# A change to a kernel

A Trainium2 kernel in raw Bass. Each change is traced through the code before it is run; then its result is given, and at the end why.

## The inputs

From the reference program:

~~~python
D_MODEL = 1024
BATCH = 1
SEQ = 512
DEPTH = 2
GRID_W = 64
CTX_LEN = 256
N_MIXERS = 2
N_ATTN_LAYERS = (DEPTH + N_MIXERS - 1) // N_MIXERS
N_RET_LAYERS = DEPTH // N_MIXERS
HEAD_DIM = 64
N_HEADS = D_MODEL // HEAD_DIM
N_KV_HEADS = N_HEADS // 4
GQA_GROUP = N_HEADS // N_KV_HEADS
WINDOW = 128
ATTN_BLOCK = 128
ATTN_PROJ = (N_HEADS + 2 * N_KV_HEADS) * HEAD_DIM
RET_HEADS = D_MODEL // 256
RET_QK_DIM = D_MODEL // RET_HEADS
RET_V_DIM = 2 * D_MODEL // RET_HEADS
RET_VWIDTH = 2 * D_MODEL
RET_CHUNK = 128
RET_PROJ = 2 * D_MODEL + 2 * RET_VWIDTH
D_FF = -(-8 * D_MODEL // (3 * 256)) * 256
ROPE_BASE = 10000.0
EPS = 1e-6
NEG_INF = -1e30
HY_WIDTH = D_MODEL // 4
HY_GROUPS = 4
ATT_WIDTH = D_MODEL // 2
ATT_HEADS = 4
ATT_HEAD_DIM = ATT_WIDTH // (2 * ATT_HEADS)
POOL_WINDOWS = (2, 4, 8, 16)
POOL_WIDTH = D_MODEL - HY_WIDTH - ATT_WIDTH
POOL_GROUP = POOL_WIDTH // len(POOL_WINDOWS)
IN_WIDTH = 3 * HY_WIDTH + 3 * ATT_WIDTH + POOL_WIDTH
ROPE_THETA = 500000.0
def setup_inputs(seed=0):
    out = dict(first_inputs(seed))
    for name, value in second_inputs(seed + 1).items():
        if name != "x":
            out[name + "_2"] = value
    return out
def setup_inputs(seed=0):
    import zlib
    import numpy as np
    out = dict(_drawn_inputs(seed))
    spreads = {}
    factors = {'norm1_g': 4.291,
     'norm2_g': 4.164,
     'attn_q_norm': 8.0,
     'attn_k_norm': 8.0,
     'attn_sink': 8.0,
     'ret_gn_g': 6.874,
     'hy_conv_b_2': 3.981,
     'hy_fb1_2': 5.807,
     'hy_freq1_2': 5.002,
     'hy_fb2_2': 4.341,
     'hy_freq2_2': 5.056,
     'att_lq1_2': 8.0,
     'att_lk1_2': 4.78,
     'att_lk2_2': 9.41,
     'att_subln_g_2': 3.531,
     'pool_b_2': 7.455,
     'pool_scale_2': 3.926,
     'moe_bgc_2': 5.582,
     'moe_bgf_2': 28.236,
     'ple_bg_2': 27.55,
     'att_lq2_2': 3.278}
    for name, (base, spread) in spreads.items():
        noise = np.random.default_rng([zlib.crc32(name.encode()), seed]).standard_normal(out[name].shape)
        drawn = base * np.exp(spread * noise) if base else spread * noise
        out[name] = jnp.asarray(drawn.astype(out[name].dtype))
    for name, factor in factors.items():
        out[name] = (out[name] * factor).astype(out[name].dtype)
    return out
~~~

## The kernel

This version passes the check below. Parts that the changes do not touch are left out, as marked.

~~~python
import itertools
import math
from contextlib import ExitStack
import numpy as np
import concourse.bass as bass
from concourse import mybir
from concourse.alu_op_type import AluOpType as ALU
F32 = mybir.dt.float32
F32R = mybir.dt.float32r
ACT = mybir.ActivationFunctionType
AX = mybir.AxisListType
P = 128
D = 1024
S = 512
# ... lines 15 to 20 left out
ROWS = 32
NUNIT = (2 * S + 16 * (ROWS - 1)) // ROWS
NQ = -(-NUNIT // 4)
EW = 6144
PLACES = (14336, 31400, 39680, 6144, 24576)
# ... lines 26 to 28 left out
MAGIC = 12582912.0
# ... lines 30 to 53 left out
UNITS = _plan()
# ... lines 55 to 62 left out
class Nothing:
    def then_inc(self, sem, by):
        return self
NOTHING = Nothing()
class Engine:
    def __init__(self, e):
        self.e, self.met, self.at = e, {}, ()
    def wait_ge(self, sem, value):
        if self.met.get(sem.name, 0) < value:
            self.met[sem.name] = value
            if self.e is not None:
                self.e.wait_ge(sem, value)
    def matmul(self, o, w, x, first, last):
        return NOTHING if self.e is None else self.e.matmul(o, w, x, start=first, stop=last)
# ... lines 77 to 80 left out
    def tensor_copy(self, *a):
        return NOTHING if self.e is None else self.e.tensor_copy(*a)
# ... lines 83 to 86 left out
    def scalar_tensor_tensor(self, *a):
        return NOTHING if self.e is None else self.e.scalar_tensor_tensor(*a)
# ... lines 89 to 96 left out
    def memset(self, o, v):
        return NOTHING if self.e is None else self.e.memset(o, v)
    def stream_shuffle(self, o, x, mask):
        return NOTHING if self.e is None else self.e.stream_shuffle(o, x, mask)
    def dma_start(self, o, i):
        return NOTHING if self.e is None else self.e.dma_start(o, i)
    def dma_if(self, used, o, i):
        return NOTHING if self.e is None else self.e.dma_start(o, i, cond=used)
    def indirect_dma_start(self, *a):
        return NOTHING if self.e is None else self.e.indirect_dma_start(*a)
    def registers(self, name, x, n, high):
        if self.e is None:
            return [0] * n
        regs = [self.e.alloc_register(f"{name}{z}") for z in range(n)]
        self.e.reg_load(regs if n > 1 else regs[0], x)
        return [self.e.snap(r, min_val=0, max_val=h) for r, h in zip(regs, high)]
    def wait_count(self, sem, value):
        if self.e is not None:
            self.e.wait_ge(sem, value)
    def value_load(self, x, low, high):
        return 0 if self.e is None else self.e.value_load(x, min_val=low, max_val=high)
class Signal:
    def __init__(self, sem):
        self.sem, self.n, self.table, self.sure = sem, 0, {}, False
    def restart(self):
        self.n, self.sure = 0, True
    def done(self, *events, by=1):
        self.n += by
        for event in events:
            self.table[event] = self.n
        return self.sem, by
    def mark(self, event):
        self.table[event] = self.n
    def at(self, event):
        return self.sem, self.value(event)
    def value(self, event):
        return self.table[event] if self.sure else self.table.get(event, 0)
    def now(self):
        return self.sem, self.n
class Ring:
    def __init__(self, aps):
        self.aps, self.n, self.place, self.back, self.before = aps, 0, {}, {}, ()
# ... lines 139 to 144 left out
    def of(self, name):
        return self.aps[self.place.get(name, 0) % len(self.aps)]
# ... lines 147 to 149 left out
    def give(self, name, *counts):
        self.back[self.place.get(name, -1)] = counts
    def behind(self, name, q):
        return self.back.get(self.place[name] + 1 + q - len(self.aps), ())
def build(nc, io, out):
    ctx = ExitStack()
    with ctx:
        def sb(name, shape, dt=F32):
            return ctx.enter_context(nc.sbuf_tensor(name, shape, dt))
        signals, rings = [], []
        def signal(name):
            signals.append(Signal(ctx.enter_context(nc.semaphore(name))))
            return signals[-1]
# ... lines 163 to 165 left out
        XF = sb("XF", [P, NX])
        rt_at = nc.sbuf_base
        xf_at = rt_at - 4 * NX
        RT = sb("RT", [P, NR], F32R)
        RTX = nc.alloc_sbuf_tensor_at("RTX", [P, NR], F32, offset=rt_at)
        RTF = RT[:, :].bitcast(F32)
        bf_at = nc.sbuf_base
        BF = sb("BF", [P, NB])
        BFR = nc.alloc_sbuf_tensor_at("BFR", [P, NB], F32R, offset=bf_at)
        RAW = sb("RAW", [P, 2, UB * P])
        WH = sb("WH", [P, 3, UB * P], F32R)
        WL = sb("WL", [P, 3, UB * P], F32R)
        ALL = nc.alloc_sbuf_tensor_at("ALL", [P, (nc.sbuf_base - xf_at) // 4], F32, offset=xf_at)
        PRM = sb("PRM", [P, NPRM])
        IDT = sb("IDT", [P, P])
        MEAN = {n: sb(f"MEAN{n}", [P, P]) for n in (128, 512, 1024)}
        BD64 = sb("BD64", [P, P])
        SM = sb("SM", [P, 1100])
        SCR = sb("SCR", [P, 9, 512])
# ... lines 185 to 196 stand in the diff
        class Pair:
            def __init__(self, at, tiles, n):
                def view(t, a):
                    return t[:, a:a + tiles * n].rearrange("p (k t) -> p k t", k=tiles)
# ... lines 201 to 208 left out
        pe_done, act_done, dve_done, pool_done = (signal("s_" + n) for n in ("pe", "act", "dve", "pool"))
        prm_in, x_in, zero_out, placed, result_out = (signal(n) for n in ("l_prm", "l_x", "l_zero", "l_sc", "l_out"))
        const_in = {n: signal("l_" + n) for n in ("c_a", "c_f", "c_m", "pt0", "pt1")}
        xb_in, ob_out = ([signal(f"{n}{z}") for z in range(2)] for n in ("l_xb", "l_ob"))
# ... lines 213 to 219 stand in the diff
            a = small[0]
            small[0] += n
            assert small[0] <= 488
            return SM[:, a:a + n]
# ... lines 224 to 229 left out
        class Weights:
            def __init__(self):
                n = len(UNITS)
                self.raw_aps = [RAW[:, i, :] for i in range(2)]
                self.raw_in = [signal(f"l_w{i}") for i in range(2)]
                self.parts = [(WH[:, i, :], WL[:, i, :]) for i in range(3)] + [
                    (RT[:, a:a + 1024], RT[:, a + 1024:a + 2048]) for a in (13312, 15360, 16384)]
                self.plain = [name in ("dft", "idft") for name, i in UNITS]
                self.raw, self.part, self.raw_before, self.part_before = [], [], [], []
                turn, held = [0, 0], {}
                for u, (name, i) in enumerate(UNITS):
# ... lines 241 to 243 left out
                    self.raw_before.append(held.get(("r", r)))
                    held[("r", r)] = u
# ... lines 246 to 255 left out
                    self.part_before.append(held.get(("p", p)))
                    if p is not None:
                        held[("p", p)] = u
                    if name.startswith("wout"):
                        held[("p", 3)] = u
                    if name.startswith("ple"):
                        held[("p", 4)] = u
                    if name == "ff0":
                        held[("p", 5)] = u
# ... lines 265 to 269 left out
            def left_at(self, u):
                p, b = self.part_before[u], self.raw_before[u]
                return max(0 if p is None else pe_done.value(("unit", p)),
                           pe_done.value(("unit", b)) if b is not None and self.plain[b] else 0,
                           pe_done.value(("eo", 0, NQ - 1, 1)) if UNITS[u][0] == "win1" else 0)
# ... lines 275 to 277 left out
        def load_unit(sp, u):
            name, i = UNITS[u]
            r, b = W.raw[u], W.raw_before[u]
            if b is not None:
                sp.wait_ge(*(pe_done.at(("unit", b)) if W.plain[b] else W.lo_done(b)))
            if (name, i) in (("win1", 0), ("win1", 1)):
                sp.wait_ge(*pe_done.at(("eo", 0, NQ - 1, 1)))
            sp.dma_start(W.raw_aps[r], io[name][i]).then_inc(*W.raw_in[r].done(("raw", u), by=16))
        def hi_upto(act, event, last=len(UNITS)):
            while W.high < len(UNITS):
                u = W.high
                if u > last or W.left_at(u) > pe_done.value(event):
# ... lines 290 to 294 left out
                if W.part_before[u] is not None:
                    act.wait_ge(*pe_done.at(("unit", W.part_before[u])))
                act.wait_ge(*W.raw_in[W.raw[u]].at(("raw", u)))
                act.activation(hi, W.raw_aps[W.raw[u]], ACT.Copy).then_inc(*act_done.done(("hi", u)))
        def lo_upto(pool, event, last=len(UNITS)):
            while W.next_low < len(UNITS):
# ... lines 301 to 304 left out
                if u > last or W.left_at(u) > pe_done.value(event):
# ... lines 306 to 319 left out
        def next_block(pe):
            if W.b == UB:
                W.unit, W.b = next_unit(pe), 0
# ... lines 323 to 327 left out
        def act_constants(act, name, place, at, event):
            src = io[name]
            act.dma_start(BF[:, at:at + src.shape[1]], src).then_inc(*const_in[place].done(event, by=16))
        def take_bank(pe, name, n=512):
            o = bank.take(name)[:, 0:n]
            for count in bank.empty(name):
                pe.wait_ge(*count)
            return o
# ... lines 336 to 353 left out
        def pe_project_pair(pe, keys, parts, ready):
# ... lines 355 to 357 left out
            for i, k in itertools.product(range(len(parts)), range(8)):
                j = parts[i][0]
                for z, key in enumerate(keys):
                    if i == k == 0:
                        us.append((next_unit(pe), W.u))
                    unit, u = us[z]
# ... lines 364 to 388 left out
        def three(pe, o, w, x, first, last, events=()):
# ... lines 390 to 528 left out
        def ada_row(b):
            row = (BF[:, 12288:12800], SCR[:, 8, :], RTX[:, 11264:11776])[b // 2]
# ... lines 531 to 543 left out
        def sp_ada(sp, a, b):
            for m in range(a, b):
                if m >= 40:
                    sp.wait_ge(*pe_done.at(("ada", m - 8)))
                elif m >= 32:
                    sp.wait_ge(*pe_done.at(("q", 7, 1)))
                elif m >= 19:
                    sp.wait_ge(*pe_done.at(("ada", m - 3)))
                elif m >= 12:
                    sp.wait_ge(*pe_done.at(("ada", m - 12)))
                sp.dma_start(ada_slot(m), io["ada0"][m]).then_inc(*ada_in[m % 12].done(("ada", m), by=16))
        def sp_ada1(sp, m):
            sp.wait_ge(*(dve_done.at(("ada1", m - 6)) if m >= 6 else dve_done.at("attention over")))
            sp.dma_start(RING1[m % 6], io["ada1"][m]).then_inc(*ada_in[m % 6].done(("ada1", m), by=16))
# ... lines 558 to 563 left out
        def pe_ada(pe):
            pe.wait_ge(*prm_in.at("all"))
# ... lines 566 to 585 left out
        def act_start(act):
            act.dma_start(PRM[:, :], io["prm"]).then_inc(*prm_in.done(by=16))
            act.dma_start(IDT[:, :], io["ident"]).then_inc(*prm_in.done("all", by=16))
            act.dma_start(XF[:, :], io["xt"]).then_inc(*x_in.done("x", by=16))
            act.wait_ge(*prm_in.at("all"))
# ... lines 591 to 594 left out
            act.activation(IDR[:, :], IDT[:, :], ACT.Copy).then_inc(*act_done.done("idr"))
# ... lines 596 to 626 left out
        def dve_ada(dve):
# ... lines 628 to 638 left out
            dve.wait_ge(*prm_in.at("all"))
# ... lines 640 to 1025 left out
        def act_att(act):
# ... lines 1027 to 1029 left out
            act.activation(ONER, SM[:, 960:1088], ACT.Copy).then_inc(*act_done.done("masks"))
# ... lines 1031 to 1117 left out
        def dve_att(dve):
            dve.memset(SM[:, 960:1088], 1.0).then_inc(*dve_done.done())
# ... lines 1120 to 1202 left out
        def pool_diagonals(pool, g, blk):
# ... lines 1204 to 1209 left out
            pool.tensor_tensor(DG[blk % 2].rearrange("p (h q) -> p h q", h=4), eye,
                               dmax[:, c:c + 4].unsqueeze(2).to_broadcast([P, 4, P]), ALU.mult).then_inc(
                *pool_done.done(("dg", g, blk)))
        def pool_sink(pool, g, blk):
# ... lines 1214 to 1219 left out
            pool.tensor_tensor(ESD[n % 2].rearrange("p (h q) -> p h q", h=4), eye,
                               es[:, c:c + 4].unsqueeze(2).to_broadcast([P, 4, P]), ALU.mult).then_inc(
# ... lines 1222 to 1319 left out
        def act_zero_rows(act, n):
            if n == 0:
                act.wait_ge(*dve_done.at("zero"))
            if n < NQ:
                for z in range(2):
                    act.dma_start(HD[n * P:n * P + P, 512 * z:512 * z + 512], ZERO).then_inc(*zero_out.done("all", by=16))
# ... lines 1326 to 1510 left out
            def own():
                dve.wait_ge(*dve_done.now())
# ... lines 1513 to 1610 left out
        def pool_ret(pool):
            rms_pool(pool, "ret", XP, "ff0")
            for h in range(4):
# ... lines 1614 to 1624 left out
                for half in range(2):
                    for tl in range(6):
                        lo_upto(pool, ("rv", h, half, tl))
                    if half == 0:
                        pool.wait_ge(*act_done.at(("M1", h)))
                        pool.tensor_tensor(M1[:, 384:512], M1[:, 384:512], IDT[:, :], ALU.add).then_inc(*pool_done.done())
# ... lines 1631 to 1738 left out
        def pe_mix(pe, i):
# ... lines 1740 to 1759 left out
            for c in range(2):
                for k in range(4):
                    o = take_bank(pe, ("vkT", i, c, k))
                    pe.wait_ge(*dve_done.at(("vT", i)))
                    pe.transpose(o[:, 0:P], vT[:, c, k * P:k * P + P], IDT[:, :]).then_inc(*pe_done.done(("vkT", i, c, k)))
# ... lines 1765 to 1800 left out
        def pe_forward(pe, i, n, a):
# ... lines 1802 to 1816 left out
            if a:
                t.then_inc(*pe_done.done(("ft", i, m, cs), *([("unit", at)] if cs else [])))
        def pe_back(pe, i, z):
# ... lines 1820 to 1826 left out
            t.then_inc(*pe_done.done(("unit", W.u), ("back", i, z)))
# ... lines 1828 to 1833 left out
        def pe_attention2(pe, i):
            def first(*banks):
# ... lines 1836 to 1913 left out
        def act_mix(act, i):
            act.wait_ge(*const_in["c_a"].at(("c_2", i)))
            act.activation(WG[:, 0, :], wg, ACT.Copy).then_inc(*act_done.done(("wg", i)))
            act.wait_ge(*zero_out.at("all"))
# ... lines 1918 to 1998 left out
            act.dma_start(LTB, io["c_m"]).then_inc(*const_in["c_m"].done(("c_m", i), by=16))
            act.wait_ge(*pe_done.at(("aT", i, 3, 3)))
            for z in range(2):
                act.dma_start(PTS[z], io[f"pt{i}"][:, z, :]).then_inc(*const_in[f"pt{z}"].done(("pt", i), by=16))
# ... lines 2003 to 2050 left out
        def dve_mix(dve, i):
            lam = 0.8 - 0.6 * math.exp(-0.3 * i)
            def own():
                dve.wait_ge(*dve_done.now())
# ... lines 2055 to 2151 left out
            for m in range(8):
                dve.wait_ge(*pe_done.at(("wo", i, m, 0)))
# ... lines 2154 to 2156 left out
            def own():
                dve.wait_ge(*dve_done.now())
# ... lines 2159 to 2181 left out
            def own():
                dve.wait_ge(*dve_done.now())
# ... lines 2184 to 2195 left out
        def dve_hidden(dve, i, z):
            a, k = HID[z]
            fb, fr = pc(("fb1", "fb2")[z], i)[0:64, :], pc(("fr1", "fr2")[z], i)[0:64, :]
            def own():
                dve.wait_ge(*dve_done.now())
# ... lines 2201 to 2204 left out
            dve.tensor_scalar(k, a, 1.0 / (2 * math.pi), MAGIC, ALU.mult, ALU.add).then_inc(*dve_done.done())
            own()
            dve.tensor_scalar(k, k, -MAGIC, None, ALU.add).then_inc(*dve_done.done())
# ... lines 2208 to 2221 left out
            def own():
                dve.wait_ge(*dve_done.now())
# ... lines 2224 to 2260 left out
        def pool_rot(pool, i, m, last=len(UNITS)):
# ... lines 2262 to 2268 left out
        def pool_mix(pool, i):
# ... lines 2270 to 2314 left out
            for m in range(8):
                lo_upto(pool, ("wo", i, m, 0))
# ... lines 2317 to 2321 left out
        LGT = SM[:, 512:592].rearrange("p (a c) -> p a c", a=4)
        def region(a, n):
            return SM[:, a + 128:a + 128 + n]
        gmx, oh, gw = region(464, 4), region(468, 16), region(484, 4)
        fs, e16 = region(488, 16), region(504, 16)
        m1, m2, a1, a2 = region(584, 4), region(588, 4), region(592, 16), region(608, 16)
        w1, w2, nf = region(688, 4), region(692, 4), region(696, 4)
# ... lines 2329 to 2334 stand in the diff
            return z.rearrange("p (a c) -> p a c", a=4)
        def pe_embed(pe, i, m):
            if m:
                pe_project(pe, ("eg", i, m), 8, XO, h_pair)
            pe_project(pe, ("ep", i, m), 2, XO, lambda k, j: PT.pair(k), lambda k, j: [pool_done.at(("pt", i, k))])
        def act_embed(act, i, m):
# ... lines 2341 to 2348 left out
            hi_upto(act, ("ep", i, m, 0))
        def dve_embed(dve, i, m):
            s = sig_ring.of(("sg", i, m))
            dve.wait_ge(*act_done.at(("sg", i, m)))
            dve.wait_ge(*pe_done.at(("ep", i, m, 0)))
            dve.tensor_tensor(s, bank.of(("ep", i, m, 0)), s, ALU.mult).then_inc(*dve_done.done())
            bank.give(("ep", i, m, 0), dve_done.now())
            dve.wait_ge(*dve_done.now())
            dve_plus_alpha_h(dve, m, s, None, ("x", ("ln2", i), m))
            sig_ring.give(("sg", i, m), dve_done.now())
        def pool_embed(pool, i, m):
            lo_upto(pool, ("eg", i, m, 0))
            lo_upto(pool, ("ep", i, m, 0))
        def pe_route(pe, i):
            s = ("ln1", i)
            o = take_bank(pe, ("lg", i))
            pe.wait_ge(*pool_done.at(("wg", i)))
            gate = take_bank(pe, ("eg", i, 0, 0))
# ... lines 2367 to 2373 left out
            o = take_bank(pe, ("lgT", i))
            pe.wait_ge(*act_done.at(("lg", i)))
            for tl in range(4):
                t = pe.transpose(o[:, 20 * tl:20 * tl + 20], LGS[0:20, tl * P:tl * P + P], IDT[0:20, 0:20])
                if tl < 2:
                    t.then_inc(*(in_free, out_free)[tl].done(("first", i)))
# ... lines 2380 to 2382 left out
            o = take_bank(pe, ("pl", i))
            pe.wait_ge(*const_in["c_m"].at(("c_m", i)))
            pe.wait_ge(*dve_done.at(("tot", i)))
            pe.matmul(o[:, 0:64], LTB[:, 0:128], QQ, True, False)
            pe.matmul(o[:, 0:64], MEAN[128][:, :], CM, False, True)
            pe.matmul(o[:, 64:80], MEAN[128][:, :], TOT, True, True).then_inc(*pe_done.done(("pl", i)))
            for tl in range(4):
                for z in range(2):
                    o = take_bank(pe, ("tk", i, tl, z))
                    for q in range(4):
                        k = 4 * z + q
                        pe.matmul(o[:, q * P:q * P + P], HS[0].hi[:, k, tl * P:tl * P + P], IDR[:, :], True, False)
# ... lines 2395 to 2400 stand in the diff
            pe_done.mark(("h used", s))
            pe_turn_block(pe, i, 0)
            pe_turn_block(pe, i, 1)
        def act_route(act, i):
# ... lines 2405 to 2431 left out
        def dve_route(dve, i):
            def own():
                dve.wait_ge(*dve_done.now())
            def tt(o, a, b, op, *events):
                dve.tensor_tensor(o, a, b, op).then_inc(*dve_done.done(*events))
            def ts(o, a, c1, c2, op1, op2, *events):
                if op2 is None:
                    dve.tensor_scalar(o, a, c1, None, op1).then_inc(*dve_done.done(*events))
                else:
                    dve.tensor_scalar(o, a, c1, c2, op1, op2).then_inc(*dve_done.done(*events))
            def first_max(dst, src, mxv):
                dve.reduce_max(mxv, src).then_inc(*dve_done.done())
                own()
                tt(v4(dst), src, mxv.unsqueeze(2).to_broadcast([P, 4, 4]), ALU.is_equal)
                own()
                ts(nf, v4(dst)[:, :, 0], -1.0, 1.0, ALU.mult, ALU.add)
# ... lines 2448 to 2461 left out
            tt(v4(e16), LGT[:, :, 0:4], gmx.unsqueeze(2).to_broadcast([P, 4, 4]), ALU.subtract, ("e16", i))
# ... lines 2463 to 2467 left out
            for g in range(4):
                sel = v4(oh)[:, :, g].unsqueeze(2).to_broadcast([P, 4, 4])
# ... lines 2470 to 2480 left out
            ts(w1, w2, 1.0, None, ALU.add, None)
# ... lines 2482 to 2488 left out
            for src, dst in ((a1, M1s), (a2, M2s)):
                for g in range(4):
                    sel = v4(oh)[:, :, g].unsqueeze(2).to_broadcast([P, 4, 4])
                    tt(dst.rearrange("p (a g c) -> p a g c", a=4, g=4)[:, :, g, :], v4(src), sel, ALU.mult)
            own()
            tt(QQ, M1s, M2s, ALU.add)
            dve.memset(CM[:, 0:16], 0.0).then_inc(*dve_done.done())
            own()
            for z in range(1, 5):
                tt(CM[:, 16 * z:16 * z + 16] if z < 4 else TOT, CM[:, 16 * z - 16:16 * z], QQ[:, 16 * z - 16:16 * z], ALU.add,
# ... lines 2499 to 2507 left out
            ts(NBL, o[:, 64:80], 0.12109375, MAGIC / 4, ALU.add, ALU.add)
            own()
            ts(ZZ[0][:, 8:24], NBL, -MAGIC / 4, None, ALU.add, None)
            own()
            for n, z in enumerate((1, 2, 4, 8)):
# ... lines 2513 to 2515 left out
            tt(v4(QQ), v4(o[:, 0:64]), ZZ[0][:, 7:23].unsqueeze(1).to_broadcast([P, 4, 16]), ALU.add)
            bank.give(("pl", i), dve_done.now())
            own()
            for z, M in enumerate((M1s, M2s)):
                tt(M, M, QQ, ALU.mult)
# ... lines 2521 to 2523 left out
            ts(PLACE[:, :], pos, float(P), None, ALU.mult, None, ("pos", i))
# ... lines 2525 to 2529 left out
            size, some, ranks = CM[:, 0:16], CM[:, 16:32], (CM[:, 32:56], QQ[:, 0:24])
            before, after = M1s[:, 0:48].rearrange("p (a e) -> p a e", a=3), M2s[:, 0:32].rearrange("p (a e) -> p a e", a=2)
            found, held = QQ[:, 24:27], QQ[:, 27:29]
# ... lines 2533 to 2535 left out
            tt(size, upto, sums, ALU.subtract)
            own()
            ts(some, size, 0.0, None, ALU.is_gt, None)
            ts(ranks[0][:, 8:24], size, 0.0, None, ALU.is_gt, None)
            ts(before[:, 0, :], upto, UNIT, None, ALU.is_le, None)
# ... lines 2541 to 2543 left out
            for n, z in enumerate((1, 2, 4, 8)):
# ... lines 2545 to 2547 left out
            dve.reduce_sum(found, before).then_inc(*dve_done.done())
            ts(ranks[1][:, 0:1], ranks[0][:, 23:24], -1.0, None, ALU.add, None)
            own()
            tt(found[:, 1:2], found[:, 1:2], ranks[1][:, 0:1], ALU.min)
            own()
            ts(after[:, 0, :], ranks[0][:, 7:23], found[:, 1:2], -float(len(PLACES)), ALU.subtract, ALU.is_le)
            dve.scalar_tensor_tensor(after[:, 1, :], TURN, found[:, 1:2], AWAY, ALU.is_le, ALU.mult).then_inc(*dve_done.done())
            own()
            tt(after[:, 0, :], after[:, 0, :], size, ALU.mult)
            own()
# ... lines 2558 to 2572 stand in the diff
                pool.wait_ge(*act_done.at(("pt", i, z)))
                pool.tensor_tensor(PT.lo[:, z, :], PTS[z], PT.hf[:, z, :], ALU.subtract).then_inc(*pool_done.done(("pt", i, z)))
            for m in range(4):
                pool_embed(pool, i, m)
            pool.wait_ge(*dve_done.at(("pos", i)))
            pool.wait_ge(*zero_out.at("all"))
            for tl in range(4):
                pool.wait_ge(*dve_done.at(("tk", i, tl)))
                pool.wait_ge(*act_done.at(("tk", i, tl)))
                for z in range(2):
                    rows = bass.IndirectOffsetOnAxis(PLACE[:, 4 * z + tl:4 * z + tl + 1], 0)
# ... lines 2584 to 2590 stand in the diff
        HV = [flat[:, 3072 + 256 * z:3328 + 256 * z] for z in range(2)]
        OB = [RTX[:, 6144 + 1024 * z:7168 + 1024 * z] for z in range(2)]
# ... lines 2593 to 2620 stand in the diff
        def copies(n, u):
            return COPIES[STEPS.index((n, u)) % 2]
        def wait_copy(eng, i, n, u):
            if u in (0, 4):
                eng.wait_ge(*unit_in[n][u // 4].at((i, n, u // 4)))
            before = step_before(n, u)
            eng.wait_ge(*pe_done.at(("step", i) + before if before else ("ep", i, 7, 0)))
        def act_copy(act, i, n, u):
            wait_copy(act, i, n, u)
            act.activation(copies(n, u)[2], ALL[:, bass.ds(act.at[n] + 1024 * u, 1024)], ACT.Copy).then_inc(
                *act_done.done(("cp", i, n, u)))
        def dve_copy(dve, i, n, u):
            wait_copy(dve, i, n, u)
            for g in range(2):
                dve.tensor_copy(copies(n, u)[g], ALL[:, bass.ds(dve.at[NQ * g + n] + 1024 * u, 1024)]).then_inc(
                    *dve_done.done(("cp", i, n, u)))
        def pe_step(pe, i, n, u, outs, x, first, last, events):
            if u in (0, 4):
                pe.wait_ge(*unit_in[n][u // 4].at((i, n, u // 4)))
            pe.wait_ge(*dve_done.at(("cp", i, n, u)))
            pe.wait_ge(*act_done.at(("cp", i, n, u)))
            for z in range(2):
                for g in range(4):
                    w = copies(n, u)[g - 1][:, 512 * z:512 * z + 512] if g else ALL[:, bass.ds(pe.at[n] + 1024 * u + 512 * z, 512)]
                    t = pe.matmul(outs[z][32 * g:32 * g + 32, :], x[z][:, 32 * g:32 * g + 32], w, first[z], last[z])
                    if z and not g and u in (3, 5):
                        t.then_inc(*(in_free if u == 3 else out_free).done())
                t.then_inc(*pe_done.done(*events[z], *([("step", i, n, u)] if z else [])))
        def pe_turn_block(pe, i, n):
            for z in range(2):
                o = take_bank(pe, ("xt", i, n, z))
                pe.wait_ge(*xb_in[n % 2].at(("xb", i, n)))
                for q in range(4):
                    t = pe.transpose(o[:, q * P:q * P + P], XB[n % 2][:, (4 * z + q) * P:(4 * z + q + 1) * P], IDT[:, :])
                t.then_inc(*pe_done.done(("xt", i, n, z)))
        def pe_way_in(pe, i, n):
            o = take_bank(pe, ("wi", i, n))
# ... lines 2658 to 2664 left out
        def pe_turn_hidden(pe, i, n):
            o = take_bank(pe, ("at", i, n))
            pe.wait_ge(*dve_done.at(("av", i, n)))
            for q in range(2):
                t = pe.transpose(o[:, q * P:q * P + P], HV[n % 2][:, q * P:q * P + P], IDT[:, :])
            t.then_inc(*pe_done.done(("at", i, n)))
        def pe_way_out(pe, i, n):
            if n + 2 < NQ:
                pe_turn_block(pe, i, n + 2)
            o = [take_bank(pe, ("eo", i, n, z)) for z in range(2)]
            pe.wait_ge(*act_done.at(("at", i, n)))
            for f in range(2):
                x = AT[n % 2][:, f, :]
# ... lines 2678 to 2684 stand in the diff
                if n + 1 < NQ:
                    pe_way_in(pe, i, n + 1)
                else:
                    pe_turn_hidden(pe, i, n)
# ... lines 2689 to 2698 left out
        def pe_gather(pe, i):
            for role, n in [("gt", n) for n in range(4)] + [("mu2", 0), ("mu2", 1), ("var2", 0), ("var2", 1), ("gt", 4), ("gt", 5)]:
                bank.take((role, i, n))
            def first(role, n):
                for count in bank.empty((role, i, n)):
                    pe.wait_ge(*count)
            def rows(tl):
                for z in range(2):
                    q = 2 * tl + z
                    if tl < 3:
                        first("gt", q)
# ... lines 2710 to 2721 left out
            def mean(tl):
                if tl < 2:
                    first("mu2", tl)
# ... lines 2725 to 2731 left out
            def variance(tl):
                if tl < 2:
                    first("var2", tl)
# ... lines 2735 to 2753 left out
        def act_load_block(act, i, n):
            if n < NQ:
                act.wait_ge(*placed.at(("sc", i)))
                act.wait_ge(*dve_done.at(("route", i)))
                if n >= 2:
                    act.wait_ge(*pe_done.at(("xt", i, n - 2, 1)))
                act.dma_start(XB[n % 2], HD[n * P:n * P + P, :]).then_inc(*xb_in[n % 2].done(("xb", i, n), by=16))
        def act_turn_block(act, i, n):
            if n == 1:
                act.wait_ge(*dve_done.at(("x", ("ln2", i), 7)))
# ... lines 2764 to 2783 left out
        def act_way_out(act, i, n):
# ... lines 2785 to 2787 left out
                act.wait_ge(*pe_done.at(("eo", i, n, z)))
                act.activation(OB[n % 2][:, 512 * z:512 * z + 512], bank.of(("eo", i, n, z)), ACT.Copy).then_inc(
                    *act_done.done(("ob", i, n)))
                bank.give(("eo", i, n, z), act_done.now())
# ... lines 2792 to 2798 stand in the diff
                if (n, u) == (1, 1):
                    act_way_in(act, i, 0)
                elif u == 1 and n >= 2:
                    act_way_out(act, i, n - 2)
                elif u == 3 and n:
                    act_hidden_turned(act, i, n - 1)
                elif u == 5 and n + 1 < NQ:
                    act_way_in(act, i, n + 1)
                    if n + 2 < NQ:
                        act_turn_block(act, i, n + 2)
            act_hidden_turned(act, i, NQ - 1)
            act_way_out(act, i, NQ - 2)
            act_way_out(act, i, NQ - 1)
            if i == 0:
                act_constants(act, "c_21", "c_a", 0, ("c_2", 1))
                hi_upto(act, ("eo", i, NQ - 1, 1), unit_of("win1", 1))
            act_table(act, ACT.Sqrt)
            r = sq_ring.take(("rr", ("ln2", i), 0))
# ... lines 2817 to 2836 left out
        def act_result(act):
            g, b = ln_parts("ln2", 1)
# ... lines 2839 to 2844 left out
        def pool_result(pool):
            g, b = ln_parts("ln2", 1)
# ... lines 2847 to 2852 left out
        def sp_result(sp):
            for tl in range(4):
                for z, done in enumerate((act_done, pool_done)):
                    sp.wait_ge(*done.at(("out", tl)))
                    sp.dma_start(out[:, 4 * z:4 * z + 4, tl * P:tl * P + P], X[:, 4 * z:4 * z + 4, tl * P:tl * P + P]
# ... lines 2858 to 2864 stand in the diff
                if (n, u) == (1, 1):
                    dve_way_in(dve, i, 0)
                elif (n, u) == (NQ - 1, 4):
                    dve_way_in(dve, i, n)
                elif u == 0 and n >= 2:
                    dve_way_in(dve, i, n - 1)
            r = sq_ring.of(("rr", ("ln2", i), 0))
            def add(tl):
                for z in range(2):
                    x = X[:, 4 * z:4 * z + 4, tl * P:tl * P + P]
                    dve.wait_ge(*pe_done.at(("gt", i, tl, z)))
                    dve.wait_ge(*dve_done.at(("x", ("ln2", i), 7)))
# ... lines 2877 to 2879 left out
            def centre(tl):
                dve.wait_ge(*pe_done.at(("mu2", i, tl)))
                dve.wait_ge(*dve_done.at(("xa", i, tl, 1)))
                mu = end_bank(i, "mu2", tl)[:, 0:P].unsqueeze(1).to_broadcast([P, 8, P])
                dve.tensor_tensor(tokens(tl), tokens(tl), mu, ALU.subtract).then_inc(*dve_done.done(("c2", i, tl)))
                bank.give(("mu2", i, tl % 2), dve_done.now())
            def inverse(tl):
                a = r[:, tl * P:tl * P + P]
                dve.wait_ge(*act_done.at(("root2", i, tl)))
                dve.reciprocal(a, a).then_inc(*dve_done.done(("rr", ("ln2", i), 0), ("rr2", i, tl)))
                if i == 1:
                    dve.wait_ge(*dve_done.now())
                    dve.tensor_tensor(tokens(tl), tokens(tl), a.unsqueeze(1).to_broadcast([P, 8, P]), ALU.mult).then_inc(
# ... lines 2893 to 2905 left out
        def dve_gates(dve, i):
            for tl in range(4):
                for c, w in enumerate((w1, w2)):
                    dve.tensor_scalar(GATE[2 * tl + c], IDT[:, :], w[:, tl:tl + 1], None, ALU.mult).then_inc(
# ... lines 2910 to 2926 left out
        def pool_experts(pool, i):
            for n in (NQ - 2, NQ - 1):
                pool.wait_ge(*ob_out[n % 2].at(("ob", i, n)))
            pool.wait_ge(*pe_done.at(("xt", i, NQ - 1, 1)))
            for tl in range(4):
                for z in range(2):
                    g = 2 * tl + z
                    rows = bass.IndirectOffsetOnAxis(PLACE[:, 4 * z + tl:4 * z + tl + 1], 0)
                    pool.indirect_dma_start(GOT[g], None, OD, rows).then_inc(*got_in[g].done(("g", i, tl), by=16))
            if i == 0:
                lo_upto(pool, ("eo", i, NQ - 1, 1), unit_of("win1", 1))
# ... lines 2938 to 2950 left out
        def act_program(act):
# ... lines 2952 to 2961 left out
            for i in range(2):
# ... lines 2963 to 2966 left out
                if i == 0:
                    act_norms(act, ("ln2", i), ln_parts("ln2", i)[1], ("ln1", i))
            act_result(act)
        def dve_program(dve):
# ... lines 2971 to 2977 left out
            for i in range(2):
# ... lines 2979 to 2982 left out
                if i == 0:
                    dve_norms(dve, ("ln2", i), *ln_parts("ln2", i), ("ln1", i))
        def pool_program(pool):
# ... lines 2986 to 2991 left out
            for i in range(2):
# ... lines 2993 to 2996 left out
                if i == 0:
                    pool_layer_norm(pool, ("ln2", i), ("ln1", i))
            pool_result(pool)
        def sp_program(sp):
            ada_after = {0: (12, 16), 3: (16, 19), 7: (19, 32), 18: (32, 48)}
# ... lines 3002 to 3010 stand in the diff
                    sp_ada1(sp, u - first - 4)
            sp_result(sp)
        for _ in range(2):
            pe_program(Engine(None))
# ... lines 3015 to 3026 left out
def shape_constants():
# ... lines 3028 to 3091 left out
    place = np.array([PLACES[e % len(PLACES)] for e in range(16)])
    c["c_m"] = np.concatenate([lower, (p % NQ + p // NQ / 4)[:, None], np.arange(16)[None] + np.zeros((P, 1)),
# ... lines 3094 to 3110 left out
def _rows(v):
    return np.broadcast_to(v.reshape(1, -1), (P, v.size))
# ... lines 3113 to 3116 left out
def layouts(a):
# ... lines 3118 to 3138 left out
    for n, (at, w) in PCOLS.items():
# ... lines 3140 to 3143 left out
    wo = a["attn_w_o"][0]
# ... lines 3145 to 3150 left out
    r, wo = a["ret_w_qkvg"][0], a["ret_w_o"][0]
# ... lines 3152 to 3188 left out
def kernel(**inputs):
# ... lines 3190 to 3194 left out
    arrays, io = {}, {}
    for name, v in layouts(a).items():
        arrays[f"in_{name}"] = v
        io[name] = nc.dram_tensor(f"in_{name}", v.shape, mybir.dt.from_np(v.dtype), kind="ExternalInput").ap()
# ... lines 3199 to 3203 left out
~~~

## The check

Each version is built for the chip and then run in the instruction-level simulator with its race detector on. The run must end, and the outputs must be finite and agree with the reference within bounds. A version can fail by a data race, a semaphore race, a deadlock, NaN or inf, wrong values, a read of memory that it has not written, or a refusal by the build. The simulator fills memory that was never written with NaN and refuses most reads of bytes that still belong to an earlier tile.

## Change 1, to the kernel above

~~~diff
--- before.py
+++ after.py
@@ -185,12 +185,9 @@
         IDR = sb("IDR", [P, P], F32R)
         TBL = sb("TBL", [P, 64])
         PLACE = sb("PLACE", [P, 8], mybir.dt.uint32)
-        EXT = sb("EXT", [P, 4], mybir.dt.int32)
         WG = sb("WG", [P, 2, 160], F32R)
         HD = nc.dram_tensor("placed_in", (NQ * P, D), F32, kind="Internal").ap()
         OD = nc.dram_tensor("placed_out", (NQ * P, D), F32, kind="Internal").ap()
-        ED = nc.dram_tensor("units", (4 * NQ, 4), mybir.dt.int32, kind="Internal").ap()
-        EA = nc.dram_tensor("unit_places", (4 * NQ, 1), mybir.dt.int32, kind="Internal").ap()
         PS = ctx.enter_context(nc.psum_tensor("PS", [P, 8, 512], F32))
         PSF = PS[:, :, :].rearrange("p a b -> p (a b)")
         XS = [XF[:, 0:4096].rearrange("p (k t) -> p k t", k=8), XF[:, 4096:6144].rearrange("p (k t) -> p k t", k=8)]
@@ -213,7 +210,7 @@
         got_in = [signal(f"l_g{z}") for z in range(8)]
         ada_in = [signal(f"l_a{z}") for z in range(12)]
         unit_in = [[signal(f"l_q{n}{z}") for z in range(2)] for n in range(NQ)]
-        in_free, out_free, table_in = (signal(n) for n in ("s_in", "s_out", "l_tab"))
+        in_free, out_free = signal("s_in"), signal("s_out")
         bank = ring([PS[:, i, :] for i in range(8)])
         small = [0]
         def sm(n):
@@ -2329,6 +2326,7 @@
         M1s, M2s, CM, QQ = (SM[:, c:c + 64] for c in (832, 896, 960, 1024))
         NBL, TOT, ZZ = SM[:, 512:528], SM[:, 576:592], [SM[:, 528:552], SM[:, 552:576]]
         pos = SM[:, 512:520]
+        VALUES = QQ[:, 30:33]
         sig_ring = ring([scr(0), scr(1), scr(2), scr(3)])
         TOK = BF[:, 2728:6824].rearrange("p (a f) -> p a f", a=4)
         def v4(z):
@@ -2395,6 +2393,11 @@
                         t = pe.matmul(o[:, q * P:q * P + P], HS[0].lo[:, k, tl * P:tl * P + P], IDR[:, :], False, True)
                     t.then_inc(*pe_done.done(("tk", i, tl, z)))
             pe_embed(pe, i, 4)
+            o = take_bank(pe, ("un", i))
+            pe.wait_ge(*dve_done.at(("un", i)))
+            for c in range(3):
+                t = pe.matmul(o[0:1, 4 * NQ * c:4 * NQ * c + 4 * NQ], VALUES[:, c:c + 1], IDT[:, 0:4 * NQ], True, True)
+            t.then_inc(*pe_done.done(("un", i)))
             pe_embed(pe, i, 5)
             pe_embed(pe, i, 6)
             pe_embed(pe, i, 7)
@@ -2558,15 +2561,28 @@
             dve.reduce_sum(held, after).then_inc(*dve_done.done())
             own()
             ts(held[:, 0:1], held[:, 0:1], 0.375, MAGIC, ALU.add, ALU.add)
-            ts(EXT[:, 0:1], found[:, 0:1], 15.0, None, ALU.min, None)
-            ts(EXT[:, 1:2], held[:, 1:2], 0.0, None, ALU.add, None)
-            ts(EXT[:, 2:3], found[:, 2:3], 0.0, None, ALU.add, None)
-            own()
-            ts(EXT[:, 3:4], held[:, 0:1], in_free.value(("first", i)) - MAGIC, None, ALU.add, None, ("route", i))
+            ts(found[:, 0:1], found[:, 0:1], 15.0, None, ALU.min, None)
+            own()
+            dve.scalar_tensor_tensor(VALUES[:, 0:1], found[:, 2:3], 16.0, found[:, 0:1], ALU.mult, ALU.add).then_inc(*dve_done.done())
+            ts(VALUES[:, 1:2], held[:, 1:2], 0.0, None, ALU.add, None)
+            own()
+            ts(held[:, 0:1], held[:, 0:1], in_free.value(("first", i)) - MAGIC, None, ALU.add, None)
+            own()
+            dve.scalar_tensor_tensor(VALUES[:, 2:3], found[:, 1:2], 2.0, held[:, 0:1], ALU.is_ge, ALU.add).then_inc(
+                *dve_done.done(("un", i)))
             dve_embed(dve, i, 4)
+            turned = bank.of(("un", i))[0:1, 0:12 * NQ]
+            dve.wait_ge(*pe_done.at(("un", i)))
+            dve.tensor_copy(EXR.rearrange("p (j c) -> p c j", c=3), turned.rearrange("p (c j) -> p c j", c=3)).then_inc(
+                *dve_done.done())
+            dve.tensor_copy(EXA, turned[:, 4 * NQ:8 * NQ]).then_inc(*dve_done.done(("route", i)))
+            bank.give(("un", i), dve_done.now())
             dve_embed(dve, i, 5)
             dve_embed(dve, i, 6)
             dve_embed(dve, i, 7)
+            dve.wait_ge(*dve_done.at(("x", ("ln2", i), 7)))
+            dve.memset(found[:, 0:1], 0.0).then_inc(*in_free.done(("all", i)))
+            dve.memset(found[:, 1:2], 0.0).then_inc(*out_free.done(("all", i)))
             dve_gates(dve, i)
         def pool_route(pool, i):
             for z in range(2):
@@ -2584,7 +2600,7 @@
                     pool.indirect_dma_start(HD, rows, TOK[:, tl, :], None).then_inc(*placed.done(("sc", i), by=16))
             for m in range(4, 8):
                 pool_embed(pool, i, m)
-        EXR, EXA = SM[0:1, 832:1024].bitcast(mybir.dt.int32), SM[0:1, 1024:1072].bitcast(mybir.dt.int32)
+        EXR, EXA = SM[0:1, 832:832 + 12 * NQ].bitcast(mybir.dt.int32), SM[0:1, 976:976 + 4 * NQ].bitcast(mybir.dt.int32)
         XB = [XF[:, 4096:5120], XF[:, 5120:6144]]
         XT = [flat[:, a:a + 1024].rearrange("p (k t) -> p k t", k=8) for a in (2048, 0)]
         AT = [flat[:, 1024 + 256 * z:1280 + 256 * z].rearrange("p (k t) -> p k t", k=2) for z in range(2)]
@@ -2593,28 +2609,32 @@
         GOT = [TOK[:, z, :] for z in range(4)] + [BF[:, 10024:11048], BF[:, 11048:12072]] + XB
         COPIES = [[RTX[:, 14336 + 1024 * z:15360 + 1024 * z] for z in range(3)], [RTX[:, 17408:18432], RAW[:, 0, :], RAW[:, 1, :]]]
         def sp_experts(sp, i):
+            unit = {}
+            def load(j, z):
+                a, size, sem = ((0, 4096, in_free), (4096, 2048, out_free))[z]
+                if not z:
+                    c = 3 * (j % 4 * NQ + j // 4)
+                    unit[j] = (*sp.registers(f"unit{i}_{j}_", EXR[:, c:c + 2], 2, (31, max(PLACES))),
+                               sp.value_load(EXR[:, c + 2:c + 3], 1, 2 * NQ + 4))
+                row, to, free = unit[j]
+                sp.wait_count(sem.sem, free)
+                sp.dma_if(row // 16, ALL[:, bass.ds(to + a, size)], io[f"moe{i}"][bass.ds(row % 16, 1), :, a:a + size].rearrange(
+                    "a p f -> (a p) f")).then_inc(*unit_in[j // 4][z].done((i, j // 4, z), by=16))
+            def units(n):
+                return range(4 * n, min(4 * n + 4, NUNIT))
+            sp.wait_ge(*pe_done.at(("wo", i, 7, 0)))
             sp.wait_ge(*dve_done.at(("route", i)))
-            sp.dma_start(ED, EXT[0:4 * NQ, :]).then_inc(*table_in.done(by=16))
-            sp.dma_start(EA, EXT[0:4 * NQ, 1:2]).then_inc(*table_in.done(("made", i), by=16))
-            sp.wait_ge(*table_in.at(("made", i)))
-            sp.dma_start(EXR, ED.rearrange("j c -> (j c)").unsqueeze(0)).then_inc(*table_in.done(by=16))
-            sp.dma_start(EXA, EA.rearrange("j c -> (j c)").unsqueeze(0)).then_inc(*table_in.done(("table", i), by=16))
-            sp.wait_ge(*table_in.at(("table", i)))
-            sp.wait_ge(*pe_done.at(("wo", i, 7, 0)))
-            for j in range(NUNIT):
-                if j == 2:
-                    sp.wait_ge(*pe_done.at(("ep", i, 7, 0)))
-                if j == 3:
-                    sp.wait_ge(*dve_done.at(("x", ("ln2", i), 7)))
-                if j == 4:
-                    sp.wait_ge(*placed.at(("sc", i)))
-                c = 4 * (j % 4 * NQ + j // 4)
-                row, to, new = sp.registers(f"unit{i}_{j}_", EXR[:, c:c + 3], 3, (15, max(PLACES), 1))
-                free = sp.value_load(EXR[:, c + 3:c + 4], 1, 2 * NQ + 2)
-                for z, (a, n, sem) in enumerate(((0, 4096, in_free), (4096, 2048, out_free))):
-                    sp.wait_count(sem.sem, free)
-                    sp.dma_if(new, ALL[:, bass.ds(to + a, n)], io[f"moe{i}"][bass.ds(row, 1), :, a:a + n].rearrange(
-                        "a p f -> (a p) f")).then_inc(*unit_in[j // 4][z].done((i, j // 4, z), by=16))
+            load(0, 0)
+            load(1, 0)
+            load_unit(sp, UNITS.index((f"ple{i}", 9)))
+            load(2, 0)
+            load(3, 0)
+            sp.wait_ge(*placed.at(("sc", i)))
+            for n in range(NQ):
+                for j in units(n + 1):
+                    load(j, 0)
+                for j in units(n):
+                    load(j, 1)
         def step_before(n, u):
             t = STEPS.index((n, u))
             return STEPS[t - 2] if t >= 2 else None
@@ -2678,7 +2698,7 @@
                 pe_step(pe, i, n, 4 + f, o, [x, x], (f == 0, f == 0), (f == 1, f == 1),
                         [[("eo", i, n, z)] if f else [] for z in range(2)])
         def pe_experts(pe, i):
-            pe.wait_ge(*table_in.at(("table", i)))
+            pe.wait_ge(*dve_done.at(("route", i)))
             pe.at = pe.registers(f"at{i}_", EXA[:, 0:NQ], NQ, [max(PLACES)] * NQ)
             pe_way_in(pe, i, 0)
             for n in range(NQ):
@@ -2792,7 +2812,7 @@
             act.wait_ge(*act_done.at(("ob", i, n)))
             act.dma_start(OD[n * P:n * P + P, :], OB[n % 2]).then_inc(*ob_out[n % 2].done(("ob", i, n), by=16))
         def act_experts(act, i):
-            act.wait_ge(*table_in.at(("table", i)))
+            act.wait_ge(*dve_done.at(("route", i)))
             act.at = act.registers(f"at{i}_", EXA[:, 3 * NQ:4 * NQ], NQ, [max(PLACES)] * NQ)
             for n, u in STEPS:
                 act_copy(act, i, n, u)
@@ -2858,7 +2878,7 @@
                                  ).then_inc(*result_out.done("all", by=16))
             sp.wait_ge(*result_out.at("all"))
         def dve_experts(dve, i):
-            dve.wait_ge(*table_in.at(("table", i)))
+            dve.wait_ge(*dve_done.at(("route", i)))
             dve.at = dve.registers(f"at{i}_", EXA[:, NQ:3 * NQ], 2 * NQ, [max(PLACES)] * 2 * NQ)
             for n, u in STEPS:
                 dve_copy(dve, i, n, u)
@@ -3002,9 +3022,10 @@
             sp_ada(sp, 0, 12)
             first = UNITS.index(("ff0", 0))
             for u, (name, i) in enumerate(UNITS):
-                load_unit(sp, u)
                 if name.startswith("ple") and i == 9:
                     sp_experts(sp, int(name[3:]))
+                else:
+                    load_unit(sp, u)
                 if u in ada_after:
                     sp_ada(sp, *ada_after[u])
                 if 0 <= u - first - 4 < 48:
~~~

### Trace

1. Hunks in order.
   - EXT, ED, EA and `table_in` go.
   - VALUES = QQ[:, 30:33] comes, which is SM 1054:1057.
   - pe_route takes a bank ("un", i) and runs three matmuls into it.
   - dve_route builds VALUES, copies PSUM to EXR and EXA, and adds two memsets that increment in_free and out_free as ("all", i).
   - EXR moves to SM 832:976 and EXA to 976:1024, NQ being 12.
   - sp_experts is rewritten: in halves first, out halves later, and `ple` unit 9 loaded inside it.
   - PE, ACT and DVE wait on ("route", i) instead of the table.
   - sp_program no longer loads `ple` unit 9 itself.

2. Shapes. NUNIT = (1024 + 496) // 32 = 47 and NQ = 12, so 4·NQ = 48. Each matmul has a [128,1] stationary operand and a [128,48] moving one, with output [1,48]; three fill 144 columns of one bank. All use start=True in the same bank and quadrant. Nothing accumulates across them, and the Trainium skill's PSUM page says `first_mm` clears bits, not data, so the three disjoint outputs survive. VALUES is written on all 128 partitions before ("un", i), the last write signalling it and the earlier ones preceding it on the same queue. Places up to 39680 are exact in fp32.

3. Index order. A partition p holds unit 4·(p % 12) + p // 12. SP reads c = 3·(j % 4·12 + j // 4): j = 0 gives 0, j = 5 gives 3·13 = 39, j = 46 gives 3·35 = 105. The copy `"p (j c) -> p c j"` puts value c of partition j at 3j + c. EXA takes PSUM 48:96, the places. These agree.

4. Does the new EXR/EXA overlap something live? SM 832:1024 is M1s, M2s and CM. Their last readers (`before`, `after`, `size`) finish by the `own()` behind `reduce_sum(held, after)`. QQ begins at 1024, so VALUES and found are outside. The gates w1, w2 lie at 816:824. No clash.

5. Does moving `ple` unit 9 behind the route wait deadlock? Each m takes 10 blocks (eg 8, ep 2), a unit holds 8, so ep 4 ends at block 49, in unit 6. Units 0 to 8 are loaded before sp_experts, so ("un", i) and ("route", i) do not need unit 9. load(0,0) and load(1,0) concern ranks 0 and 1 and wait only for the first count. Unit 9 follows, then embed 7 can run and the memsets after it can fire. No cycle shows in the printed lines.

6. Which waits left with the old loop? Old j == 2 waited for ("ep", i, 7, 0), j == 3 for ("x", ("ln2", i), 7), j == 4 for placed. The replacement is a count: `VALUES[:, 2:3]` = (rank >= 2) + held + `in_free.value(("first", i))`. A rank of 2 or more is meant to wait for the memset ("all", i), issued after `dve.wait_ge(*dve_done.at(("x", ("ln2", i), 7)))`. The placed wait remains, before any j >= 4.

7. Runtime counts of in_free, layer 0: the lgT transpose with tl = 0 gives 1; the memset gives 2; pe_step at u == 3 gives one for each of 12 blocks, reaching 14. The steps come after the memset because pe_step waits for the DVE copy ("cp", ...), which is later in the DVE queue. Layer 0 uses first = 1, so rank >= 2 waits for 2. That is the memset, as needed.

8. Runtime counts, layer 1: the transpose makes 15, the memset 16, the steps 17 to 28. So the base should be 15. The bound `2 * NQ + 4` = 28 matches this.

9. What does `in_free.value(("first", 1))` return? Signal.done adds to `self.n` in the order in which Python runs the programs. The dry run calls `pe_program(Engine(None))` as a whole first, over both layers. PE calls of done: first 0 gives 1, twelve steps give 13, first 1 gives 14. The DVE calls for ("all", 0) and ("all", 1) are made in another program, dve_program; since PE runs to its end first, they number 27 and 28. The table entry is therefore 14, not 15. The later dry calls are left out, but the printed first call already fixes PE's two layers as consecutive.

10. Consequence in layer 1. Rank 0 and 1 wait for 14, met by layer 0's last step; route still implies the transposes ran, since DVE uses their output. Rank 2 to 4 waits for 15, which is the layer 1 transpose itself, long before the memset at 16. Rank >= 5 waits for one step fewer than required.

11. Is anything else protecting the rank 2 load? SP has passed ("wo", 1, 7, 0), ("route", 1), the raw buffer wait of unit 9, and from j = 4 placed. Route follows only DVE embed 4. Placed follows the tk scatters, whose PE matmuls precede embed 4. None waits for PE embeds 5 to 7.

12. What lies at place 39680? PLACES spans are 6144 words; COPIES takes 1024-word rows from RAW, so RAW is 2048 words and WH and WL 3072 each. WH plus WL is exactly 6144, and the old `j == 2` wait on ("ep", i, 7, 0), the last use of the split weights, fits that place. NB is in a left-out line, so the address is inferred. Place 6144 is the start of RT, which the old code guarded by ("x", ("ln2", i), 7) as well. Both loads now lack their guard in layer 1.

13. Does routing reach rank 2? 1024 assignments over 16 experts yield about 64 each, two or three units; anything using more than two experts has such a unit among j = 2 to 46.

14. Could it appear as a semaphore race? The increments are ordered first, memset, steps, so each count has one meaning; the wait is merely one too low. It is too weak, so it cannot hang either.

15. Forecast: layer 0 runs correctly; in layer 1 the expert weight DMAs for rank >= 2 are not ordered after the remaining embed reads and writes of those bytes, and recycled places are refilled one block early. The race detector should report a data race; wrong values would only come behind it.

Verdict before the run: it fails with a data race (chance of passing: 10 in 100).

### Result

The version failed with a data race.

~~~text
RaceCondition: Single-core race (core 0)
WRITE(ALL_51) without proper synchronization with prior op READ(WH) which is PE instruction #12680, but this WRITE is only synchronized with PE instructions through #12678. The current op is SDMA packets on HWDGE queue of SP (qSPDynamicHW) engines 0,1,2,3,4,5,6,7,8,9,10,11,12,13,14,15 (#438 on engine 0).
Prior Instruction I-25690 :  PE Matmult out=[dt.float32@PS_set+512:[[4096, 128], [1, 512]]] in=[dt.float32r@RT_set+4096:[[18432, 128], [1, 512]], dt.float32r@WH_set+256:[[3072, 128], [1, 128]]] start_tensor_calc=False stop_tensor_calc=False tile_size=(128, 128) tile_position=(0, 0) 
Current Instruction I-3388 :  SP DMACopy out=[dt.float32@ALL_51_set:R[SP_tmp_3372][[45824, 128], [1, 4096]], R64[SP_bcreg0_lo:SP_bcreg0_hi]] in=[dt.float32@in_moe1_set:R[SP_tmp_3386][[6144, 128], [1, 4096]], R64[SP_bcreg0_lo:SP_bcreg0_hi]] queue=qSPDynamicHW mode=Copy oob_is_err=False cce_op=AluOpType.bypass single_packet=False ant_dge_precooked=True  update:S[l_q00]+=16
~~~

## Trying a fix

Steps 9 and 10 found it: the write from `in_moe1` on l_q00 is a block 0 in half of layer 1, let through at 15 instead of 16, so PE's #12680 may still read WH. Layer 1's base needs layer 0's memset; both semaphores share this base.

~~~diff
--- before.py
+++ after.py
@@ -2567,5 +2567,5 @@
             ts(VALUES[:, 1:2], held[:, 1:2], 0.0, None, ALU.add, None)
             own()
-            ts(held[:, 0:1], held[:, 0:1], in_free.value(("first", i)) - MAGIC, None, ALU.add, None)
+            ts(held[:, 0:1], held[:, 0:1], in_free.value(("first", i)) + i - MAGIC, None, ALU.add, None)
             own()
             dve.scalar_tensor_tensor(VALUES[:, 2:3], found[:, 1:2], 2.0, held[:, 0:1], ALU.is_ge, ALU.add).then_inc(
~~~

Layer 0 keeps base 1; layer 1 gets 15, so rank 2 and above wait for 16, the memset after the last embed, and rank 5 and above for the right block's step. The largest count, 15 + 1 + 12 = 28, stays within the bound of `value_load`. Each awaited step needs only loads issued earlier, so a deadlock is unlikely. The remaining risk is a later layer 1 fault hidden by this race, which left-out lines could hold. Chance of passing: 86 in 100.

The patched version passed the check.

The run confirms that the race is gone and that no later fault showed in layer 1; the patched version was not run on a chip. The patch cures the fault for `in_free` and `out_free` alike and gives up no part of the change. "The largest count" of 28 is only an upper limit: 28 is where `in_free` ends, and a wait likely stops at 27. "Each awaited step needs only loads issued earlier" rests partly on the left-out STEPS.

## Why change 1 failed

A wait for at least a count orders only what precedes the increments that make up that count at run time. `Signal.done` numbers them in the order in which Python runs the programs. Before the change, the `j == 2` wait for `("ep", i, 7, 0)` protected the bytes of `WH`.

A chip could give wrong values too: the code lets weights be overwritten before PE reads them, and the Trainium skill, under "Trainium Architecture — The Big Picture", says that engines synchronize only through semaphores.

The trace in hindsight. The forecast was right. Steps 7 to 10 decided it: 14 from the dry run against 15 at run time, and the pass of the patched version, whose base for layer 1 is 14 + 1 = 15, bears that count out.

Step 12 called its address inferred because NB is left out. The message settles it: ALL has a pitch of 45824 words and ends behind WH and WL, which take 3072 words each, so WH starts at 45824 - 6144 = 39680.

Step 10's claim about rank 5 and above rests on `held[:, 0:1]`, the sum of `after[:, 0, :]`, whose rank scan is partly left out, and was not run in isolation. If it holds, the patched version lacks that fault too, since the same base is raised by one.

To carry over. When a change lets a second engine increment a semaphore whose expected counts are numbered by dry-running the engine programs one after another, recount the values in run-time order past the first layer, above all where the count replaces explicit waits.
